# PEER top-16 candidate grid cut from 256 to 62 pairs per head, with new position decoding and a new layout of the vector scratch

A Trainium2 kernel in raw Bass, reviewed for correctness before it was run.

## The reference

~~~python
import jax, jax.numpy as jnp
from jax import lax
import numpy as np
D_MODEL = 1024
BATCH = 1
SEQ = 1024
DEPTH = 1
DEC_BATCH = 1
DEC_SEQ = 64
PAST_LEN = 1024
CHUNK = 64
WINDOW = 128
WINDOW_CHUNKS = WINDOW // CHUNK
HEAD_DIM = 64
ATTN_HEADS = 8
KV_HEADS = 2
ATTN_GROUP = ATTN_HEADS // KV_HEADS
RET_HEADS = 8
RET_HEAD_DIM = 64
ATTN_WIDTH = ATTN_HEADS * HEAD_DIM
KV_WIDTH = KV_HEADS * HEAD_DIM
RET_WIDTH = RET_HEADS * RET_HEAD_DIM
MIX_WIDTH = ATTN_WIDTH + RET_WIDTH
IN_WIDTH = ATTN_WIDTH + 2 * KV_WIDTH + 4 * RET_WIDTH
PEER_HEADS = 8
PEER_KEYS = 128
PEER_EXPERTS = PEER_KEYS * PEER_KEYS
PEER_QDIM = 256
PEER_HALF = PEER_QDIM // 2
PEER_TOPK = 16
PEER_BLOCK = 128
EPS = 1e-6
NEG_INF = -1e30
kernel_name = "hymba_swa_retention_peer_stream_step"
def rms_norm(x, g):
    xf = x.astype(jnp.float32)
    y = xf * lax.rsqrt(jnp.mean(xf * xf, axis=-1, keepdims=True) + EPS)
    return (y * g.astype(jnp.float32)).astype(x.dtype)
def alibi_slopes():
    return jnp.asarray(2.0 ** (-8.0 * np.arange(1, ATTN_HEADS + 1) / ATTN_HEADS), dtype=jnp.float32)
def retention_log_decay():
    return jnp.asarray(np.log(1.0 - 2.0 ** (-5.0 - np.arange(RET_HEADS))), dtype=jnp.float32)
def window_attention(q, k_buf, v_buf, pos0, sinks):
    B, T = q.shape[0], q.shape[1]
    L = min(T, CHUNK)
    NB = T // L
    LK = WINDOW + L
    qb = q.reshape(B, NB, L, KV_HEADS, ATTN_GROUP, HEAD_DIM)
    idx = jnp.arange(NB)[:, None] * L + jnp.arange(LK)[None, :]
    kb = k_buf[:, idx]
    vb = v_buf[:, idx]
    q_pos = pos0 + jnp.arange(T).reshape(NB, L)
    k_pos = pos0 - WINDOW + idx
    q_chunk = q_pos // CHUNK
    k_chunk = k_pos // CHUNK
    valid = ((k_pos[:, None, :] >= 0)
             & (k_chunk[:, None, :] <= q_chunk[:, :, None])
             & (k_chunk[:, None, :] >= q_chunk[:, :, None] - WINDOW_CHUNKS))
    dist = jnp.abs(q_pos[:, :, None] - k_pos[:, None, :]).astype(jnp.float32)
    slopes = alibi_slopes().reshape(KV_HEADS, ATTN_GROUP)
    s = jnp.einsum('bnqkgd,bnskd->bnkgqs', qb, kb).astype(jnp.float32) * (HEAD_DIM ** -0.5)
    s = s - slopes[None, None, :, :, None, None] * dist[None, :, None, None, :, :]
    s = jnp.where(valid[None, :, None, None, :, :], s, NEG_INF)
    sink = jnp.broadcast_to(
        sinks.astype(jnp.float32).reshape(KV_HEADS, ATTN_GROUP)[None, None, :, :, None, None],
        s.shape[:-1] + (1,))
    p = jax.nn.softmax(jnp.concatenate([s, sink], axis=-1), axis=-1)[..., :-1]
    o = jnp.einsum('bnkgqs,bnskd->bnqkgd', p.astype(vb.dtype), vb)
    return o.reshape(B, T, ATTN_WIDTH)
def retention(q, k, v, s0):
    f32 = jnp.float32
    B, T = q.shape[0], q.shape[1]
    L = min(T, CHUNK)
    NB = T // L
    qb = q.astype(f32).reshape(B, NB, L, RET_HEADS, RET_HEAD_DIM)
    kb = k.astype(f32).reshape(B, NB, L, RET_HEADS, RET_HEAD_DIM) * (RET_HEAD_DIM ** -0.5)
    vb = v.astype(f32).reshape(B, NB, L, RET_HEADS, RET_HEAD_DIM)
    lg = retention_log_decay()
    i = jnp.arange(L, dtype=f32)
    decay_intra = jnp.exp(jnp.abs(i[:, None] - i[None, :])[None] * lg[:, None, None])
    decay_in = jnp.exp((i + 1.0)[None, :] * lg[:, None])
    decay_out = jnp.exp((L - 1.0 - i)[None, :] * lg[:, None])
    decay_block = jnp.exp(L * lg)[None, :, None, None]
    scores = jnp.einsum('bnihd,bnjhd->bnhij', qb, kb) * decay_intra
    intra = jnp.einsum('bnhij,bnjhe->bnihe', scores, vb)
    kv = jnp.einsum('bnjhd,hj,bnjhe->nbhde', kb, decay_out, vb)
    def step(S, kv_n):
        return decay_block * S + kv_n, S
    s_final, s_prev = lax.scan(step, s0.astype(f32), kv)
    cross = jnp.einsum('bnihd,hi,nbhde->bnihe', qb, decay_in, s_prev)
    return (intra + cross).reshape(B, T, RET_HEADS, RET_HEAD_DIM), s_final
def head_norm(o, g):
    mu = jnp.mean(o, axis=-1, keepdims=True)
    var = jnp.mean(jnp.square(o - mu), axis=-1, keepdims=True)
    y = (o - mu) * lax.rsqrt(var + EPS)
    return y.reshape(o.shape[0], o.shape[1], RET_WIDTH) * g.astype(jnp.float32)
def peer(x, w_q, sub_keys, u_table, v_table):
    shape = x.shape
    xt = x.reshape(-1, D_MODEL)
    n_tok = xt.shape[0]
    pad = (-n_tok) % PEER_BLOCK
    xb = jnp.pad(xt, ((0, pad), (0, 0))).reshape(-1, PEER_BLOCK, D_MODEL)
    def block(xblk):
        q = (xblk @ w_q).reshape(PEER_BLOCK, PEER_HEADS, 2, PEER_HALF)
        s = jnp.einsum('thcd,hcnd->thcn', q, sub_keys).astype(jnp.float32)
        sv, si = lax.top_k(s, PEER_TOPK)
        cand = sv[:, :, 0, :, None] + sv[:, :, 1, None, :]
        cidx = si[:, :, 0, :, None] * PEER_KEYS + si[:, :, 1, None, :]
        cand = cand.reshape(PEER_BLOCK, PEER_HEADS, PEER_TOPK * PEER_TOPK)
        cidx = cidx.reshape(PEER_BLOCK, PEER_HEADS, PEER_TOPK * PEER_TOPK)
        top_s, pos = lax.top_k(cand, PEER_TOPK)
        expert = jnp.take_along_axis(cidx, pos, axis=-1)
        g = jax.nn.softmax(top_s, axis=-1)
        u = u_table[expert]
        hid = jax.nn.gelu(jnp.einsum('thkd,td->thk', u, xblk).astype(jnp.float32), approximate=False)
        v = v_table[expert]
        return jnp.einsum('thk,thkd->td', (g * hid).astype(xblk.dtype), v)
    out = lax.map(block, xb).reshape(-1, D_MODEL)[:n_tok]
    return out.reshape(shape)
def trunk_layer(x, k_cache, v_cache, s0, pos0, attn_norm_g, w_in, attn_sinks, ret_norm_g, w_out,
                ffn_norm_g, peer_w_q, peer_sub_keys, peer_u, peer_v):
    B, T = x.shape[0], x.shape[1]
    h = rms_norm(x, attn_norm_g)
    proj = h @ w_in
    splits = np.cumsum([ATTN_WIDTH, KV_WIDTH, KV_WIDTH, RET_WIDTH, RET_WIDTH, RET_WIDTH]).tolist()
    q_a, k_a, v_a, q_r, k_r, v_r, gate = jnp.split(proj, splits, axis=-1)
    k_buf = jnp.concatenate([k_cache.astype(x.dtype), k_a.reshape(B, T, KV_HEADS, HEAD_DIM)], axis=1)
    v_buf = jnp.concatenate([v_cache.astype(x.dtype), v_a.reshape(B, T, KV_HEADS, HEAD_DIM)], axis=1)
    o_a = window_attention(q_a, k_buf, v_buf, pos0, attn_sinks)
    o_r, s_new = retention(q_r.reshape(B, T, RET_HEADS, RET_HEAD_DIM),
                           k_r.reshape(B, T, RET_HEADS, RET_HEAD_DIM),
                           v_r.reshape(B, T, RET_HEADS, RET_HEAD_DIM), s0)
    o_r = head_norm(o_r, ret_norm_g) * jax.nn.silu(gate.astype(jnp.float32))
    mixed = jnp.concatenate([o_a, o_r.astype(x.dtype)], axis=-1)
    x = x + mixed @ w_out
    x = x + peer(rms_norm(x, ffn_norm_g), peer_w_q, peer_sub_keys, peer_u, peer_v)
    return x, k_buf[:, -WINDOW:], v_buf[:, -WINDOW:], s_new.astype(s0.dtype)
def setup_inputs(seed: int = 0) -> dict:
    key = jax.random.key(seed)
    ks = jax.random.split(key, 18)
    f32 = jnp.float32
    nrm = lambda k, shape, scale: jax.random.normal(k, shape, f32) * scale
    return {
        "x_prompt": nrm(ks[0], (BATCH, SEQ, D_MODEL), 1.0),
        "x_sample": nrm(ks[1], (DEC_BATCH, DEC_SEQ, D_MODEL), 1.0),
        "cache_attn_k": nrm(ks[2], (DEPTH, DEC_BATCH, WINDOW, KV_HEADS, HEAD_DIM), 1.0),
        "cache_attn_v": nrm(ks[3], (DEPTH, DEC_BATCH, WINDOW, KV_HEADS, HEAD_DIM), 1.0),
        "state_ret": nrm(ks[4], (DEPTH, DEC_BATCH, RET_HEADS, RET_HEAD_DIM, RET_HEAD_DIM), 1.0),
        "attn_norm_g": 1.0 + nrm(ks[5], (DEPTH, D_MODEL), 0.01),
        "w_in": nrm(ks[6], (DEPTH, D_MODEL, IN_WIDTH), D_MODEL ** -0.5),
        "attn_sinks": nrm(ks[7], (DEPTH, ATTN_HEADS), 0.5),
        "ret_norm_g": 1.0 + nrm(ks[8], (DEPTH, RET_WIDTH), 0.01),
        "w_out": nrm(ks[9], (DEPTH, MIX_WIDTH, D_MODEL), MIX_WIDTH ** -0.5),
        "ffn_norm_g": 1.0 + nrm(ks[10], (DEPTH, D_MODEL), 0.01),
        "peer_w_q": nrm(ks[11], (DEPTH, D_MODEL, PEER_HEADS * PEER_QDIM), D_MODEL ** -0.5),
        "peer_sub_keys": nrm(ks[12], (DEPTH, PEER_HEADS, 2, PEER_KEYS, PEER_HALF), PEER_HALF ** -0.5),
        "peer_u": nrm(ks[13], (DEPTH, PEER_EXPERTS, D_MODEL), D_MODEL ** -0.5),
        "peer_v": nrm(ks[14], (DEPTH, PEER_EXPERTS, D_MODEL), 0.5),
        "final_norm_g": 1.0 + nrm(ks[15], (D_MODEL,), 0.01),
    }
def reference(x_prompt, x_sample, cache_attn_k, cache_attn_v, state_ret, attn_norm_g, w_in, attn_sinks,
              ret_norm_g, w_out, ffn_norm_g, peer_w_q, peer_sub_keys, peer_u, peer_v, final_norm_g):
    yp, ys = x_prompt, x_sample
    bp = x_prompt.shape[0]
    kps, vps, sps, kss, vss, sss = [], [], [], [], [], []
    for l in range(DEPTH):
        params = (attn_norm_g[l], w_in[l], attn_sinks[l], ret_norm_g[l], w_out[l], ffn_norm_g[l],
                  peer_w_q[l], peer_sub_keys[l], peer_u[l], peer_v[l])
        zero_k = jnp.zeros((bp, WINDOW, KV_HEADS, HEAD_DIM), x_prompt.dtype)
        zero_s = jnp.zeros((bp, RET_HEADS, RET_HEAD_DIM, RET_HEAD_DIM), x_prompt.dtype)
        yp, kp, vp, sp = trunk_layer(yp, zero_k, zero_k, zero_s, 0, *params)
        ys, k_s, v_s, s_s = trunk_layer(ys, cache_attn_k[l], cache_attn_v[l], state_ret[l], PAST_LEN, *params)
        kps.append(kp); vps.append(vp); sps.append(sp)
        kss.append(k_s); vss.append(v_s); sss.append(s_s)
    y_prompt = rms_norm(yp, final_norm_g)
    y_sample = rms_norm(ys, final_norm_g)
    return (y_prompt, y_sample, jnp.stack(kps), jnp.stack(vps), jnp.stack(sps),
            jnp.stack(kss), jnp.stack(vss), jnp.stack(sss))
_drawn_inputs = setup_inputs
def setup_inputs(seed=0):
    import zlib
    import numpy as np
    out = dict(_drawn_inputs(seed))
    spreads = {}
    factors = {'attn_sinks': 77.236, 'ret_norm_g': 55.908, 'final_norm_g': 187.697, 'ffn_norm_g': 20.294}
    for name, (base, spread) in spreads.items():
        noise = np.random.default_rng([zlib.crc32(name.encode()), seed]).standard_normal(out[name].shape)
        drawn = base * np.exp(spread * noise) if base else spread * noise
        out[name] = __import__('jax').numpy.asarray(drawn.astype(out[name].dtype))
    for name, factor in factors.items():
        out[name] = (out[name] * factor).astype(out[name].dtype)
    return out
~~~

## The kernel before

This version passed the check below.

Parts that the change does not touch are left out, as marked.

~~~python
from contextlib import ExitStack
import numpy as np
import concourse.bass as bass
from concourse import mybir
ALU = mybir.AluOpType
ACT = mybir.ActivationFunctionType
F32 = mybir.dt.float32
I32 = mybir.dt.int32
U32 = mybir.dt.uint32
AX_X = mybir.AxisListType.X
P = 128
D = 1024
KC = D // P
CHUNK = 64
WINDOW = 128
HD = 64
HEADS = 8
KVH = 2
RH = 8
AW = HEADS * HD
KVW = KVH * HD
RW = RH * HD
IN_W = AW + 2 * KVW + 4 * RW
C_KA, C_VA = AW, AW + KVW
C_QR = AW + 2 * KVW
C_KR, C_VR, C_GT = C_QR + RW, C_QR + 2 * RW, C_QR + 3 * RW
PH = 8
NKEY = 128
TOPK = 16
HC = 2 * PH
EPS = 1e-6
SLOTS = PH * TOPK
PROMPT_BLOCKS = 8
NBLK = PROMPT_BLOCKS + 1
SAMPLE = PROMPT_BLOCKS
MASKED_DIST = 1e30 * 256
WCOLS = 512
N_IN, N_OUT, N_Q = -(-IN_W // WCOLS), D // WCOLS, 2 * PH * 128 // WCOLS
WRING = 3
EARLY = 4
UXBUF = 2
UBUF = 4
VBUF = 5
WTBUF = 2
WORK = 6144
RING = 15
QUADS_IN_RING = 4
def pieces():
    out = []
    for name, count, width in (("w_in", N_IN, IN_W), ("w_out", N_OUT, D), ("w_q", N_Q, 2 * PH * 128)):
        for p in range(count):
            whole = width - p * WCOLS < WCOLS
            out += [(name, p, half) for half in ((None,) if whole else (0, 1))]
    return out
W_PIECES = pieces()
PIECES = len(W_PIECES)
IN_PIECES = sum(name == "w_in" for name, _, _ in W_PIECES)
OUT_PIECES = sum(name == "w_out" for name, _, _ in W_PIECES)
EARLY_LOADS = 2 * EARLY + 2
def halves(name, p):
    return [(n, half) for n, (m, c, half) in enumerate(W_PIECES) if (m, c) == (name, p)]
SLOPES = [2.0 ** (-8.0 * (h + 1) / HEADS) for h in range(HEADS)]
def rows(b):
    return CHUNK if b == SAMPLE else P
def u_slots(b):
    return SLOTS // 2 if b == SAMPLE else SLOTS
def u_before(b):
    return SLOTS * b
def v_before(b):
    return P * b
def v_token(b, i):
    groups = rows(b) // 32
    return 32 * (i % groups) + i // groups
PHASES = [
    ([0], [], []),
    ([1, 2], [0], [(0, 0, 96)]),
# ... lines 77 to 85 left out
QUAD = 4
PIECE = 16
LEAD = 20
EXPERTS = NKEY * NKEY
# ... lines 90 to 95 left out
class Planner:
    def __init__(self):
        self.items, self.count, self.known, self.ended = [], 0, {}, None
    def gather(self, kind, b, k):
        self.items.append((kind, b, k))
        self.count += 1
        if self.ended and self.count >= self.ended[1] + LEAD:
            self.end()
    def end(self):
        if self.ended:
            self.items.append(("final", self.ended[0], 0))
            self.ended = None
    def u_row(self, b, k):
        if k == 0:
            self.items.append(("load", b, 0))
        self.gather("u", b, k)
        if k == u_slots(b) - 1:
            self.items.append(("weights", b, 0))
            self.known[b] = self.count
    def ready(self, b, q):
        return q > 0 or (b in self.known and self.count >= self.known[b] + LEAD)
    def quad(self, b, q):
        if q == 0:
# ... lines 119 to 125 left out
        if q == v_quads(b) - 1:
            self.ended = (b, self.count)
    def phase(self, us, vs, split, share):
        self.items = []
        u_left = [(b, k) for b in us for k in range(u_slots(b))]
        v_left = [(b, q) for b, first, end in vs for q in range(first // QUAD, end // QUAD)]
        n_u, n = len(u_left), len(u_left) + QUAD * len(v_left)
        begun = self.count
        while u_left or v_left:
            x = (self.count - begun + 1) / n
            due = n_u * (share * x / split if x < split else share + (1 - share) * (x - split) / (1 - split))
            if u_left and (n_u - len(u_left) < due or not v_left or not self.ready(*v_left[0])):
# ... lines 138 to 150 left out
PLAN = plan()
# ... lines 152 to 160 left out
class Pace:
    NORM, PIECE, ATTN, PEER = 6, 7.2, 55, 105
    BEGUN_PEER = (80, 81)
    SPARE = 6
    def __init__(self, blocks, items):
# ... lines 166 to 181 left out
        self.done = {"w_in": g * EARLY} if begun else {}
        self.width = {"norm1": self.NORM, "norm2": self.NORM, "attn": self.ATTN,
                      "peer": self.PEER, "w_in": self.PIECE, "w_out": self.PIECE, "w_q": self.PIECE}
        self.begun = begun
    def slot(self, step, n, part=0.0):
        at = self.base[step] + self.width[step] * (n - self.done.get(step, 0) + part)
        if step == "peer" and self.begun:
            at = self.base[step] + sum(self.BEGUN_PEER[:n]) + self.BEGUN_PEER[n] * part
        n = int(at / self.total * (self.slots - self.SPARE)) if self.slots else 0
        return max([n] + [end for start, end in self.floors if at >= start])
def shape_constants():
    q = np.arange(P)
    k = np.arange(-WINDOW, P)
    qc, kc = q // CHUNK, k // CHUNK
    valid = (kc[None, :] <= qc[:, None]) & (kc[None, :] >= qc[:, None] - WINDOW // CHUNK)
    dist = np.where(valid, np.abs(q[:, None] - k[None, :]), MASKED_DIST).astype(np.float32)
    lg = np.log(1.0 - 2.0 ** (-5.0 - np.arange(RH))).astype(np.float32).astype(np.float64)
    scale = HD ** -0.5
    j, i = np.arange(P)[:, None], np.arange(P)[None, :]
    seen = (j // CHUNK) <= (i // CHUNK)
    decay = np.zeros((P, 2, RH // 2, P))
# ... lines 203 to 214 left out
    iota = np.tile(np.arange(TOPK), (P, 1))
# ... lines 216 to 218 left out
CONST_WIDTHS = [WINDOW + P, RH * P, RH // 2 * P, 2 * RH, RH, TOPK, P]
def hymba_peer_program(nc, x_prompt, x_sample, cache_attn_k, cache_attn_v, state_ret, attn_norm_g, w_in,
# ... lines 221 to 226 left out
    def w_piece(n):
        name, p, half = W_PIECES[n]
        if half is None:
            return w_views[name][:, :, p * WCOLS:]
        return w_views[name][:, half * (KC // 2):(half + 1) * (KC // 2), p * WCOLS:(p + 1) * WCOLS]
# ... lines 232 to 235 left out
    x1_dram = nc.dram_tensor("x1_scratch", (NBLK, P, D), F32).ap()
    with ExitStack() as ctx:
        def sb(name, shape, dt=F32):
            return ctx.enter_context(nc.sbuf_tensor(name, shape, dt))
        def sem(name):
            return ctx.enter_context(nc.semaphore(name))
        const = sb("const", [P, sum(CONST_WIDTHS)])
        ends = np.cumsum(CONST_WIDTHS).tolist()
        cv = [const[:, e - w:e] for e, w in zip(ends, CONST_WIDTHS)]
# ... lines 245 to 262 left out
        def w_place(n):
            k = KC if W_PIECES[n][2] is None else KC // 2
            return wbuf[:, n % WRING, :].rearrange("p (k n) -> p k n", k=k)
        early = ring[:, 2:5, :].rearrange("p r n -> p (r n)")
        keys_nat = ring[:, 5:7, :].rearrange("p r (c d) -> p (r c) d", d=PH * 16)
        x_of = {0: ring[:, 0, :]}
        act_of = {0: ring[:, 1, :].rearrange("p (k t) -> p k t", t=P)}
        proj_of, pq_of = {0: early[:, 0:IN_W]}, {0: early[:, 0:HC * P]}
        for blocks, _, _ in PHASES[1:]:
            for g, b in enumerate(blocks):
                x_of[b], act_of[b] = x_in[:, g, :], actT[:, g]
                proj_of[b] = wide[:, g * IN_W:(g + 1) * IN_W]
                pq_of[b] = wide[:, g * HC * P:(g + 1) * HC * P]
        work = sb("work", [P, WORK])
        off = [0]
        def part(n):
            off[0] += n
            assert off[0] <= WORK
            return work[:, off[0] - n:off[0]]
        KW = WINDOW + P
        scores = part(HEADS * KW).rearrange("p (h k) -> p h k", h=HEADS)
        qT = part(AW).rearrange("p (j q) -> p j q", q=P)
        qrT = part(RW).rearrange("p (a q) -> p a q", q=P)
        krT = part(RW).rearrange("p (a q) -> p a q", q=P)
        qrTs = part(RW).rearrange("p (a q) -> p a q", q=P)
        k_dec = part(RW)
        gate_e = part(RW)
        retP = part(RH * P).rearrange("p (e a i) -> p e a i", e=2, a=RH // 2)
        off[0] = HEADS * KW
        probsT = part(HEADS * KW).rearrange("p (h s q) -> p h s q", h=HEADS, s=2)
        off[0] += 2 * RW
        centred = part(RW)
        squares = part(RW)
        probsT_0 = ring[:, 8, :].rearrange("p (h q) -> p h q", h=HEADS)
        g_rows = ring[0:KC, 10, 0:P]
        h2T_0 = ring[:, 9, :].rearrange("p (k t) -> p k t", t=P)
        off[0] = 0
        pqT = part(HC * P).rearrange("p (c t) -> p c t", t=P)
        sims = part(HC * NKEY).rearrange("p (c n) -> p c n", n=NKEY)
        top_f = part(HC * TOPK).rearrange("p (c k) -> p c k", k=TOPK)
        pos_f = part(2 * SLOTS).rearrange("p (s n) -> p s n", s=2)
        half_f = part(2 * SLOTS).rearrange("p (s n) -> p s n", s=2)
        expert_f = part(SLOTS)
        top_v = part(HC * TOPK).rearrange("p (c k) -> p c k", k=TOPK)
        best_v = part(PH * TOPK).rearrange("p (h k) -> p h k", k=TOPK)
        top_i = part(HC * TOPK).bitcast(U32).rearrange("p (c k) -> p c k", k=TOPK)
        best_p = part(PH * TOPK).bitcast(U32).rearrange("p (h k) -> p h k", k=TOPK)
        pos_u = part(2 * SLOTS).bitcast(U32).rearrange("p (s n) -> p s n", s=2)
        off[0] = 0
        cand = part(PH * TOPK * TOPK).rearrange("p (h n) -> p h n", h=PH)
        onehot = part(PH * TOPK * TOPK).rearrange("p (h k i) -> p h k i", h=PH, k=TOPK)
        junk = work[:, 0:D]
        cache_kT = sb("cache_kT", [P, WINDOW])
        kT_win = sb("kT_win", [P, WINDOW + P])
        v_prev = sb("v_prev", [P, KVW])
        cache_k = sb("cache_k", [P, KVW])
        cache_v = sb("cache_v", [P, KVW])
        state = sb("state", [P, RH // 2, 2 * HD])
        state_s = sb("state_s", [P, RH // 2, HD])
        state_p = sb("state_p", [P, RH // 2, HD])
        stats = sb("stats", [P, 8, HEADS])
        row_max, neg_max, sink_e, den, rden, r_sum, r_var, r_std = (stats[:, i, :] for i in range(8))
        norm_s = sb("norm_s", [P, 8])
        first_s = sb("first_s", [P, 8])
        g_stat = sb("g_stat", [P, 2, PH])
        u_idx = sb("u_idx", [P, UBUF, SLOTS], I32)
        v_idx = sb("v_idx", [P, VBUF, P], I32)
        v_num = v_idx[:, :, :].bitcast(F32)
        first_v = sb("first_v", [P, PIECE], I32)
        u_gate = sb("u_gate", [P, UBUF, SLOTS])
        hidden = sb("hidden", [P, SLOTS])
        weight = sb("weight", [P, SLOTS])
        weightT = sb("weightT", [P, WTBUF, P])
        spread = sb("spread", [P, 2 * PIECE * 32 + 31])
        x1_v = sb("x1_v", [P, D])
        fin_s = sb("fin_s", [P, 4])
        ps = ctx.enter_context(nc.psum_tensor("ps", [P, 8, 512], F32))
        B_UX, B_ACC = 4, 6
        B0_SCORES, B0_A, B0_B = 4, 6, 7
        ux_ps = ps[:, B_UX:B_UX + 2, :].rearrange("p a n -> p (a n)")
        first_in = sem("first_in")
        consts_in = sem("consts_in")
        gains_in = sem("gains_in")
        fin_in = sem("fin_in")
        cache_in = sem("cache_in")
        keys_in = sem("keys_in")
        x_landed = [sem(f"x_landed{g}") for g in range(3)]
        w_landed = [sem(f"w_landed{i}") for i in range(WRING)]
        x1_stored = [sem(f"x1_stored{g}") for g in range(3)]
        sample_packed = sem("sample_packed")
        x1_in = sem("x1_in")
        u_landed = [sem(f"u_landed{i}") for i in range(RING)]
        quad_landed = [sem(f"quad_landed{i}") for i in range(QUADS_IN_RING)]
        y_stored = sem("y_stored")
        side_stored = sem("side_stored")
# ... lines 358 to 398 left out
        class Threader:
            def __init__(self, item):
                self.item = item
            def phase(self, n):
                blocks, _, _ = PHASES[n]
                self.pace, self.todo, self.at = Pace(blocks, PLAN[n]), PLAN[n], 0
            def upto(self, n):
                while self.at < min(n, len(self.todo)):
                    self.item(*self.todo[self.at])
                    self.at += 1
            def step(self, name, n, part=0.0):
                self.upto(self.pace.slot(name, n, part))
            def rest(self):
                self.upto(len(self.todo))
        class Chain:
            def __init__(self, eng, own):
                self.eng, self.own, self.count, self.last = eng, own, {}, None
            def put(self, ins, signal=None):
                signal = signal or self.own
                ins.then_inc(signal, 1)
                self.count[signal.name] = self.count.get(signal.name, 0) + 1
                self.last = (signal, self.count[signal.name])
            def settle(self):
                self.eng.wait_ge(*self.last)
# ... lines 423 to 439 left out
        def _(sp):
# ... lines 441 to 457 left out
            def stream(blocks, ns):
                b0, G = blocks[0], len(blocks)
                for n in ns:
# ... lines 461 to 465 left out
                    if m == IN_PIECES + OUT_PIECES:
                        for g, b in enumerate(blocks):
                            T = rows(b)
# ... lines 469 to 477 left out
            def store_window_and_state(b):
                T = rows(b)
                sp.wait_ge(proj_ready, N_IN * NBLK)
                for c, old, dst_p, dst_s in ((C_KA, cache_k, new_k_prompt, new_k_sample),
                                             (C_VA, cache_v, new_v_prompt, new_v_sample)):
                    dst = (dst_s if b == SAMPLE else dst_p)[0, 0].rearrange("t h d -> t (h d)")
                    sp.dma_start(dst[WINDOW - T:WINDOW, :], proj_of[b][0:T, c:c + KVW]).then_inc(side_stored, 16)
                    if b == SAMPLE:
                        sp.wait_ge(cache_in, 64)
                        sp.dma_start(dst[0:WINDOW - T, :], old[T:WINDOW, :]).then_inc(side_stored, 16)
                sp.wait_ge(state_ready, b + 1)
                dst = (new_s_sample if b == SAMPLE else new_s_prompt)[0, 0].rearrange("(a e) d f -> e d a f", e=2)
                for e in range(2):
                    half = slice(HD * e, HD * e + HD)
                    src = state[half, :, half] if b == SAMPLE else state_p[half, :, :]
                    sp.dma_start(dst[e], src).then_inc(side_stored, 16)
            th = Threader(nothing)
            for n_phase, (blocks, _, _) in enumerate(PHASES):
                th.phase(n_phase)
                th.upto(1)
                G = len(blocks)
# ... lines 499 to 523 left out
                if blocks[-1] == SAMPLE:
# ... lines 525 to 527 left out
                    for buf, i, cols in ((u_idx, SAMPLE % UBUF, high), (u_gate, SAMPLE % UBUF, high),
                                         (u_x, SAMPLE % UXBUF, slice(0, D))):
                        width = cols.stop - cols.start
                        sp.dma_start(buf[high, i, 0:width], buf[low, i, cols]).then_inc(sample_packed, 16)
                th.rest()
            sp.wait_ge(y_stored, 16 * NBLK)
# ... lines 534 to 537 left out
        def _(pool):
# ... lines 539 to 549 left out
            for e in range(2):
                half = slice(HD * e, HD * e + HD)
                pool.dma_start(state_s[half, :, :], old[e]).then_inc(cache_in, 16)
            def gather(at, table, idx, landed, bound=None):
                if at >= RING:
                    kind, n = gathers[at - RING]
# ... lines 556 to 559 left out
                pool.indirect_dma_start(ring[:, at % RING, :], None, table,
                                        bass.IndirectOffsetOnAxis(ap=idx, axis=0), bounds_check=bound,
                                        oob_is_err=bound is None).then_inc(landed, 16)
            def item(kind, b, k):
                if kind == "u":
# ... lines 565 to 589 left out
        def _(act):
# ... lines 591 to 636 left out
            def final(v):
                T = rows(v)
# ... lines 639 to 645 left out
            def square_sum(b, g, ms, sd, sq):
                T = rows(b)
# ... lines 648 to 652 left out
                ch.put(nc.scalar.activation(norm_s[0:T, 4 + g:5 + g], norm_s[0:T, 2 + g:3 + g], ACT.Sqrt), sd)
            def scaled(b, dst, src, at):
                return nc.scalar.activation(dst, src, ACT.Copy, scale=at[0:rows(b), :])
            def four(bank, T):
# ... lines 657 to 662 left out
            def h_copied(g, b):
                T = rows(b)
# ... lines 665 to 671 left out
            def projected(blocks, chunks):
                G = len(blocks)
                for p in chunks:
                    for g, b in enumerate(blocks):
# ... lines 676 to 679 left out
                        T = rows(b)
# ... lines 681 to 690 left out
            for n_phase, (blocks, _, _) in enumerate(PHASES):
                th.phase(n_phase)
                G = len(blocks)
# ... lines 694 to 746 left out
                for g, b in enumerate(blocks):
                    if b == 0:
                        continue
                    T = rows(b)
# ... lines 751 to 812 left out
                for g, b in enumerate(blocks):
                    if b == 0:
                        continue
                    T = rows(b)
# ... lines 817 to 824 left out
                def query_copied(b, i, bank):
                    T = rows(b)
                    act.wait_ge(pq_tr, N_Q * b + i + 1)
                    ch.put(copy(pqT[:, 4 * i:4 * i + 4, 0:T], four(bank, T)), pqT_ready)
                def sims_copied(b, i, bank):
                    T = rows(b)
# ... lines 831 to 883 left out
        def _(dve):
# ... lines 885 to 902 left out
            def dot(u, k):
                n = u_before(u) + k
                if k == 0:
                    dve.wait_ge(ux_ready, u + 1)
                    if u:
                        dve.wait_ge(weight_ready, u)
                row = await_u(dve, n)
                ch.put(v_.tensor_tensor_reduce(out=row, in0=row, in1=ux_ps, scale=1.0, scalar=0.0,
                                               op0=ALU.mult, op1=ALU.add, accum_out=hidden[:, k:k + 1]), dots_done)
# ... lines 912 to 927 left out
            def final(v):
                T = rows(v)
# ... lines 930 to 938 left out
            def root(b, g, sq, ms, sd, signal=None):
                T = rows(b)
# ... lines 941 to 951 left out
            def per_head(ap, T, n):
                return ap[0:T, :].unsqueeze(2).broadcast_to([T, HEADS, n])
            def top16(values, best, where, T, count, tick, arrival=nothing):
                for half in range(2):
                    out = slice(8 * half, 8 * half + 8)
# ... lines 957 to 982 left out
            for n_phase, (blocks, _, _) in enumerate(PHASES):
                th.phase(n_phase)
                G = len(blocks)
# ... lines 986 to 998 left out
                for g, b in enumerate(blocks):
                    T = rows(b)
# ... lines 1001 to 1043 left out
                    ch.settle()
                    ch.put(v_.tensor_scalar(r_sum[0:T, :], r_sum[0:T, :], 1.0 / HD, None, ALU.mult))
                    ch.settle()
                    ch.put(v_.tensor_tensor(cen, o_ps, per_head(r_sum, T, HD), ALU.subtract), or_read)
                    ch.settle()
                    ch.put(v_.tensor_tensor(sq, cen, cen, ALU.mult))
                    ch.settle()
                    ch.put(v_.tensor_reduce(r_var[0:T, :], sq, AX_X, ALU.add))
                    ch.settle()
                    ch.put(v_.tensor_scalar(r_var[0:T, :], r_var[0:T, :], 1.0 / HD, EPS, ALU.mult, ALU.add), var_ready)
                    def state_moved():
                        dve.wait_ge(kv_done, b + 1)
                        for e in range(2):
                            half = slice(HD * e, HD * e + HD)
                            ch.put(v_.tensor_tensor(
                                state[half, :, half], state[half, :, half],
                                gblk[half, 1 if b == SAMPLE else 0, :].unsqueeze(2).broadcast_to([HD, RH // 2, HD]),
                                ALU.mult))
                        ch.settle()
                        last_prompt = b + 1 == SAMPLE
                        for e in range(2):
                            half = slice(HD * e, HD * e + HD)
                            kv = ps[half, 3 if b else B0_B, :].rearrange("p (a f) -> p a f", a=RH // 2)[:, :, half]
                            dst = state_p[half, :, :] if last_prompt else state[half, :, half]
                            ch.put(v_.tensor_tensor(dst, state[half, :, half], kv, ALU.add),
                                   state_ready if e and not last_prompt else None)
                        if last_prompt:
                            dve.wait_ge(cache_in, 64)
                            ch.settle()
                            for e in range(2):
                                half = slice(HD * e, HD * e + HD)
                                ch.put(v_.tensor_copy(state[half, :, half], state_s[half, :, :]),
                                       state_ready if e else None)
                    def gated():
                        dve.wait_ge(gate_done, b + 1)
                        ch.put(v_.tensor_tensor(gate_e[0:T, :], gate_e[0:T, :], g_ret[0:T, :], ALU.mult))
                    def free_rows():
                        if b:
                            dve.wait_ge(mix_tr, 2 * b)
                    def retained(signal):
                        dve.wait_ge(sd_ready, b + 1)
                        ch.put(v_.reciprocal(r_std[0:T, :], r_std[0:T, :]))
                        ch.settle()
                        ch.put(v_.tensor_tensor(cen, cen, per_head(r_std, T, HD), ALU.mult))
                        ch.settle()
                        ch.put(v_.tensor_tensor(h_nat[0:T, AW:AW + RW], centred[0:T, :], gate_e[0:T, :], ALU.mult),
                               signal)
                    def attended(signal):
                        dve.wait_ge(exp_ready, b + 1)
                        ch.put(v_.tensor_tensor(den[0:T, :], den[0:T, :], sink_e[0:T, :], ALU.add))
                        ch.settle()
                        ch.put(v_.reciprocal(rden[0:T, :], den[0:T, :]))
# ... lines 1096 to 1098 left out
                        ch.put(v_.tensor_tensor(h_nat[0:T, 0:AW].rearrange("p (h d) -> p h d", h=HEADS),
                                                ps[0:T, 3 if b else B0_SCORES, :].rearrange("p (h d) -> p h d", h=HEADS),
                                                per_head(rden, T, HD), ALU.mult), signal)
                    if b == 0:
                        gated()
                        free_rows()
                        attended(None)
                        retained(mixed_ready)
                        state_moved()
                    else:
# ... lines 1109 to 1111 left out
                        free_rows()
                        retained(None)
                        attended(mixed_ready)
                for p in range(N_OUT):
                    for g, b in enumerate(blocks):
                        m = p * G + g
                        th.step("w_out", p * G, (G + g + 1) / 2)
                        T = rows(b)
                        dve.wait_ge(out_done, N_OUT * b0 + m + 1)
                        x = x_of[b][0:T, p * WCOLS:(p + 1) * WCOLS]
                        ch.put(v_.tensor_tensor(x, x, ps[0:T, 2 + m % 2, 0:WCOLS], ALU.add), x1_ready)
                        if b == 0:
                            cols = slice(p * WCOLS, (p + 1) * WCOLS)
                            dve.wait_ge(gains_in, 16)
                            ch.settle()
                            ch.put(v_.tensor_tensor(h_nat[:, cols], x, g_ffn[:, cols], ALU.mult), gained)
                if b0 == 0:
                    dve.wait_ge(sq2_ready, 1)
                    ch.put(v_.tensor_scalar(first_s[:, 5:6], first_s[:, 4:5], 1.0 / D, EPS, ALU.mult, ALU.add), ms2_ready)
                    dve.wait_ge(sd2_ready, 1)
                    ch.put(v_.reciprocal(first_s[:, 7:8], first_s[:, 6:7]), rms2_known)
                    ch.settle()
                    ch.put(v_.scalar_tensor_tensor(out=u_x[:, 0, :], in0=x_of[0], scalar=first_s[:, 7:8], in1=g_ffn[:],
                                                   op0=ALU.mult, op1=ALU.mult), h2_ready)
                for g, b in enumerate(blocks):
                    if b == 0:
                        continue
                    th.step("norm2", g)
                    T = rows(b)
                    root(b, g, sq2_ready, ms2_ready, sd2_ready)
                    ch.settle()
                    if b >= UXBUF:
                        dve.wait_ge(h2_tr, 2 * (b - UXBUF + 1))
                        dve.wait_ge(ux_ready, b - UXBUF + 1)
                    ch.put(v_.scalar_tensor_tensor(out=u_x[0:T, b % UXBUF, :], in0=x_of[b][0:T, :],
                                                   scalar=norm_s[0:T, 6 + g:7 + g], in1=g_ffn[0:T, :],
                                                   op0=ALU.mult, op1=ALU.mult), h2_ready)
                if b0 == 0:
                    norm_1(following)
                for g, b in enumerate(blocks):
                    T = rows(b)
                    th.step("peer", g, 0.1)
                    ticks = [0]
                    def tick():
                        ticks[0] += 1
                        if ticks[0] % 4 == 0:
                            th.step("peer", g, 0.1 + 0.6 * ticks[0] / (5 * (HC + PH)))
                    def arrival(c):
                        if c % 4 == 0:
                            dve.wait_ge(sims_ready, 4 * b + (4 if b == 0 else c // 4 + 1))
                    if b >= UBUF:
                        dve.wait_ge(dots_done, u_before(b - UBUF) + u_slots(b - UBUF))
                        dve.wait_ge(weight_ready, b - UBUF + 1)
                    for h0, h1 in ((0, PH // 2), (PH // 2, PH)) if b == 0 else ((0, PH),):
                        H, c0, c1, e0, e1 = h1 - h0, 2 * h0, 2 * h1, TOPK * h0, TOPK * h1
                        top16(sims[:, c0:c1, :], top_v[:, c0:c1, :], top_i[:, c0:c1, :], T, 2 * H, tick,
                              arrival)
                        ch.settle()
                        ch.put(v_.tensor_copy(top_f[0:T, c0:c1, :], top_i[0:T, c0:c1, :]))
                        if G == 2 and g == 0:
                            dve.wait_ge(sims_done, N_Q * (b + 1) + N_Q)
                        pair = top_v[0:T, c0:c1, :].rearrange("p (h s) k -> p h s k", s=2)
                        shape = [T, H, TOPK, TOPK]
                        ch.put(v_.tensor_tensor(cand[0:T, h0:h1].rearrange("p h (i j) -> p h i j", i=TOPK),
                                                pair[:, :, 0, :].unsqueeze(3).broadcast_to(shape),
                                                pair[:, :, 1, :].unsqueeze(2).broadcast_to(shape), ALU.add))
                        top16(cand[:, h0:h1, :], best_v[:, h0:h1, :], best_p[:, h0:h1, :], T, H, tick)
                        ch.settle()
                        bh = best_v[0:T, h0:h1, :]
                        ch.put(v_.tensor_copy(g_stat[0:T, 0, h0:h1], best_v[0:T, h0:h1, 0]))
                        flat_p = best_p[0:T, h0:h1, :].rearrange("p h k -> p (h k)")
                        ch.put(v_.tensor_scalar(pos_u[0:T, 0, e0:e1], flat_p, 4, None, ALU.logical_shift_right))
                        ch.put(v_.tensor_scalar(pos_u[0:T, 1, e0:e1], flat_p, TOPK - 1, None, ALU.bitwise_and))
                        ch.settle()
                        ch.put(v_.tensor_tensor(bh, bh, g_stat[0:T, 0, h0:h1].unsqueeze(2).broadcast_to([T, H, TOPK]),
                                                ALU.subtract), gdiff_ready if h1 == PH else None)
                        ch.put(v_.tensor_copy(pos_f[0:T, :, e0:e1], pos_u[0:T, :, e0:e1]))
                        if g:
                            experts_turned(b - 1)
                        for s in range(2):
                            th.step("peer", g, 0.75 + 0.05 * s)
                            ch.settle()
                            hot4 = onehot[0:T, h0:h1]
                            hot = hot4.rearrange("p h k i -> p (h k) i")
                            wide_shape = [T, e1 - e0, TOPK]
                            ch.put(v_.tensor_tensor(hot, iota16[0:T].unsqueeze(1).broadcast_to(wide_shape),
                                                    pos_f[0:T, s, e0:e1].unsqueeze(2).broadcast_to(wide_shape),
                                                    ALU.is_equal))
                            ch.settle()
                            num = top_f[0:T, c0:c1, :].rearrange("p (h s) k -> p h s k", s=2)[:, :, s, :]
                            ch.put(v_.tensor_tensor(hot4, hot4, num.unsqueeze(2).broadcast_to(shape), ALU.mult))
                            ch.settle()
                            ch.put(v_.tensor_reduce(half_f[0:T, s, e0:e1], hot, AX_X, ALU.add))
                        ch.settle()
                        ch.put(v_.scalar_tensor_tensor(out=expert_f[0:T, e0:e1], in0=half_f[0:T, 0, e0:e1],
                                                       scalar=float(NKEY), in1=half_f[0:T, 1, e0:e1], op0=ALU.mult,
                                                       op1=ALU.add))
                        ch.settle()
                        ch.put(v_.tensor_copy(u_idx[0:T, b % UBUF, e0:e1], expert_f[0:T, e0:e1]),
                               expert_ready if h1 == PH else first_experts)
                    bv = best_v[0:T, :, :]
                    th.step("peer", g, 0.9)
                    dve.wait_ge(gexp_ready, b + 1)
                    ch.put(v_.tensor_reduce(g_stat[0:T, 0, :], bv, AX_X, ALU.add))
                    ch.settle()
                    ch.put(v_.reciprocal(g_stat[0:T, 1, :], g_stat[0:T, 0, :]))
                    ch.settle()
                    ch.put(v_.tensor_tensor(u_gate[0:T, b % UBUF, :].rearrange("p (h k) -> p h k", h=PH), bv,
                                            g_stat[0:T, 1, :].unsqueeze(2).broadcast_to([T, PH, TOPK]), ALU.mult),
                           expert_ready)
                    if b == 0:
                        experts_turned(0)
                th.rest()
        @block.tensor
        def _(pe):
            def item(kind, b, k):
                if kind == "v" and k % QUAD == QUAD - 1:
                    quad(b, k // QUAD)
                elif kind == "weights":
                    pe.wait_ge(weight_ready, b + 1)
                    pe.transpose(ps[:, B_UX, 0:P], weight[:], ident).then_inc(weight_tr, 1)
            def quad(v, q):
# ... lines 1234 to 1238 left out
                if q == v_quads(v) // 2:
                    T = rows(v)
# ... lines 1241 to 1245 left out
                for c in range(2):
                    for i, (t, tile) in enumerate(zip(tokens, tiles)):
                        j = 32 * (t // 32)
                        at = 32 * ((QUAD * q + i) % (2 * PIECE)) + 31 - t % 32
                        mm = pe.matmul(ps[j:j + 32, B_ACC + c, :], spread[:, at:at + 32],
                                       tile[:, 512 * c:512 * c + 512], start=(t % 32 == 0),
                                       stop=(t % 32 == 31), skip_group_check=True)
                mm.then_inc(summed, 1)
            def transposed(bank, T, src, count, signal, width=P):
                for c in range(count):
                    mm = pe.transpose(ps[0:width, bank, c * P:c * P + T], src(c), ident[0:T, 0:T])
                mm.then_inc(signal, 1)
            def h_transposed(g, b, free, count):
                T = rows(b)
                th.step("norm1", g, 0.5)
                pe.wait_ge(x_landed[place(b)], 16 * len(sharing(b)))
                if b:
                    pe.wait_ge(hT_ready, 2 * b)
                    pe.wait_ge(free, count)
                for i in range(2):
                    transposed(i, T, lambda c: x_of[b][0:T, (4 * i + c) * P:(4 * i + c + 1) * P], 4, h_tr)
            def project(blocks, grp, chunks):
                G = len(blocks)
# ... lines 1269 to 1274 left out
            def products(grp, name, p, blocks, free, signal):
                G = len(blocks)
                parts = halves(name, p)
                for i, (n, half) in enumerate(parts):
                    last = i == len(parts) - 1
                    for g, b in enumerate(blocks):
# ... lines 1281 to 1286 left out
                        w = w_place(n)
                        ks = range(KC) if half is None else range(half * (KC // 2), (half + 1) * (KC // 2))
                        for k in ks:
                            if k == ks[len(ks) // 2]:
                                th.step(name, p * G, (i * G + g + 0.5) / len(parts))
                            rowsT = h2T_0 if b == 0 and name == "w_q" else act_of[b]
                            mm = pe.matmul(ps[0:T, 2 + m % 2, 0:w.shape[-1]], rowsT[:, k, 0:T], w[:, k - ks[0], :],
                                           start=(k == 0), stop=(k == KC - 1), skip_group_check=True)
                        if last:
# ... lines 1296 to 1303 left out
            for n_phase, (blocks, _, _) in enumerate(PHASES):
                th.phase(n_phase)
                G = len(blocks)
# ... lines 1307 to 1379 left out
                for g, b in enumerate(blocks):
                    if b == 0:
                        continue
                    T = rows(b)
# ... lines 1384 to 1473 left out
                for g, b in enumerate(blocks):
                    if b == 0:
                        continue
                    T = rows(b)
# ... lines 1478 to 1555 left out
_INS = ["x_prompt", "x_sample", "cache_attn_k", "cache_attn_v", "state_ret", "attn_norm_g", "w_in", "attn_sinks",
        "ret_norm_g", "w_out", "ffn_norm_g", "peer_w_q", "peer_sub_keys", "peer_u", "peer_v", "final_norm_g"]
_OUTS = [(1, 1024, D), (1, CHUNK, D), (1, 1, WINDOW, KVH, HD), (1, 1, WINDOW, KVH, HD), (1, 1, RH, HD, HD),
         (1, 1, WINDOW, KVH, HD), (1, 1, WINDOW, KVH, HD), (1, 1, RH, HD, HD)]
def kernel(**inputs):
# ... lines 1561 to 1565 left out
    for name, a in feeds:
        arrays[f"in_{name}_dram"] = a
        args.append(nc.dram_tensor(f"in_{name}_dram", a.shape, mybir.dt.from_np(a.dtype), kind="ExternalInput").ap())
    for i, shape in enumerate(_OUTS):
        args.append(nc.dram_tensor(f"out_{i}_dram", shape, F32, kind="ExternalOutput").ap())
# ... lines 1571 to 1574 left out
~~~

## The change

The second top-16 of the PEER router only needs pairs of sorted keys that can still be among the sixteen largest sums. The grid is therefore cut to a staircase: 16 columns for row 0, 8 for rows 1 and 2, 4 for rows 3 and 4, and 2 for rows 5 to 15. The max, index and replace passes then scan 62 values per head instead of 256. The flat position is turned back into row and column with shifts, clamps and fused multiply-adds, in scratch that the smaller `cand` leaves free.

~~~diff
--- before.py
+++ after.py
@@ -27,8 +27,10 @@
 PH = 8
 NKEY = 128
 TOPK = 16
 HC = 2 * PH
+PAIR_ROWS = ((0, 1, 16), (1, 2, 8), (3, 2, 4), (5, 11, 2))
+PAIRS = sum(count * width for _, count, width in PAIR_ROWS)
 EPS = 1e-6
 SLOTS = PH * TOPK
 PROMPT_BLOCKS = 8
 NBLK = PROMPT_BLOCKS + 1
@@ -306,11 +308,13 @@
         top_v = part(HC * TOPK).rearrange("p (c k) -> p c k", k=TOPK)
         best_v = part(PH * TOPK).rearrange("p (h k) -> p h k", k=TOPK)
         top_i = part(HC * TOPK).bitcast(U32).rearrange("p (c k) -> p c k", k=TOPK)
         best_p = part(PH * TOPK).bitcast(U32).rearrange("p (h k) -> p h k", k=TOPK)
-        pos_u = part(2 * SLOTS).bitcast(U32).rearrange("p (s n) -> p s n", s=2)
         off[0] = 0
-        cand = part(PH * TOPK * TOPK).rearrange("p (h n) -> p h n", h=PH)
+        cand = part(PH * PAIRS).rearrange("p (h n) -> p h n", h=PH)
+        steps_u = part(3 * SLOTS).bitcast(U32).rearrange("p (s n) -> p s n", s=3)
+        steps_f = part(2 * SLOTS).rearrange("p (s n) -> p s n", s=2)
+        off[0] = PH * TOPK * TOPK
         onehot = part(PH * TOPK * TOPK).rearrange("p (h k i) -> p h k i", h=PH, k=TOPK)
         junk = work[:, 0:D]
         cache_kT = sb("cache_kT", [P, WINDOW])
         kT_win = sb("kT_win", [P, WINDOW + P])
@@ -1171,22 +1175,43 @@
                         if G == 2 and g == 0:
                             dve.wait_ge(sims_done, N_Q * (b + 1) + N_Q)
                         pair = top_v[0:T, c0:c1, :].rearrange("p (h s) k -> p h s k", s=2)
                         shape = [T, H, TOPK, TOPK]
-                        ch.put(v_.tensor_tensor(cand[0:T, h0:h1].rearrange("p h (i j) -> p h i j", i=TOPK),
-                                                pair[:, :, 0, :].unsqueeze(3).broadcast_to(shape),
-                                                pair[:, :, 1, :].unsqueeze(2).broadcast_to(shape), ALU.add))
+                        ch.settle()
+                        at = 0
+                        for i0, count, width in PAIR_ROWS:
+                            some = [T, H, count, width]
+                            dst = cand[0:T, h0:h1, at:at + count * width].rearrange("p h (i j) -> p h i j", i=count)
+                            ch.put(v_.tensor_tensor(dst, pair[:, :, 0, i0:i0 + count].unsqueeze(3).broadcast_to(some),
+                                                    pair[:, :, 1, 0:width].unsqueeze(2).broadcast_to(some), ALU.add))
+                            at += count * width
                         top16(cand[:, h0:h1, :], best_v[:, h0:h1, :], best_p[:, h0:h1, :], T, H, tick)
                         ch.settle()
                         bh = best_v[0:T, h0:h1, :]
                         ch.put(v_.tensor_copy(g_stat[0:T, 0, h0:h1], best_v[0:T, h0:h1, 0]))
                         flat_p = best_p[0:T, h0:h1, :].rearrange("p h k -> p (h k)")
-                        ch.put(v_.tensor_scalar(pos_u[0:T, 0, e0:e1], flat_p, 4, None, ALU.logical_shift_right))
-                        ch.put(v_.tensor_scalar(pos_u[0:T, 1, e0:e1], flat_p, TOPK - 1, None, ALU.bitwise_and))
+                        by8, by4, by2 = (steps_u[0:T, i, e0:e1] for i in range(3))
+                        row, col = (pos_f[0:T, s, e0:e1] for s in range(2))
+                        low, high = (steps_f[0:T, s, e0:e1] for s in range(2))
+                        for shifted, bits in ((by8, 3), (by4, 2), (by2, 1)):
+                            ch.put(v_.tensor_scalar(shifted, flat_p, bits, None, ALU.logical_shift_right))
                         ch.settle()
                         ch.put(v_.tensor_tensor(bh, bh, g_stat[0:T, 0, h0:h1].unsqueeze(2).broadcast_to([T, H, TOPK]),
                                                 ALU.subtract), gdiff_ready if h1 == PH else None)
-                        ch.put(v_.tensor_copy(pos_f[0:T, :, e0:e1], pos_u[0:T, :, e0:e1]))
+                        ch.put(v_.tensor_scalar(row, by8, -1.0, 0.0, ALU.add, ALU.max))
+                        ch.settle()
+                        ch.put(v_.scalar_tensor_tensor(out=row, in0=by4, scalar=-5.0, in1=row, op0=ALU.add, op1=ALU.max))
+                        ch.settle()
+                        ch.put(v_.scalar_tensor_tensor(out=row, in0=by2, scalar=-15.0, in1=row, op0=ALU.add, op1=ALU.max))
+                        ch.settle()
+                        ch.put(v_.tensor_scalar(low, row, 1.0, 2.0, ALU.min, ALU.mult))
+                        ch.put(v_.scalar_tensor_tensor(out=high, in0=row, scalar=5.0, in1=row, op0=ALU.min, op1=ALU.add))
+                        ch.settle()
+                        ch.put(v_.scalar_tensor_tensor(out=low, in0=row, scalar=3.0, in1=low, op0=ALU.min, op1=ALU.add))
+                        ch.settle()
+                        ch.put(v_.scalar_tensor_tensor(out=low, in0=low, scalar=2.0, in1=high, op0=ALU.mult, op1=ALU.add))
+                        ch.settle()
+                        ch.put(v_.scalar_tensor_tensor(out=col, in0=low, scalar=-2.0, in1=flat_p, op0=ALU.mult, op1=ALU.add))
                         if g:
                             experts_turned(b - 1)
                         for s in range(2):
                             th.step("peer", g, 0.75 + 0.05 * s)
~~~

## The check

The check is the build for the chip, then a run in the instruction-level simulator with its race detector on. The run must end, and the outputs must be finite and agree with the reference within bounds. The ways it can end:

A. it passes
B. a data race: two accesses to the same memory (SBUF, PSUM or DRAM) that nothing orders, a PSUM bank conflict among them
C. a semaphore race: a wait that different increments can meet, or an increment or clear that is not ordered with a wait and can change what the wait sees
D. deadlock or hang: instructions wait on each other for ever, whether the build finds the cycle, the simulator stops, or the run times out
E. NaN or inf turns up in an output or on the way
F. wrong values: finite, but they differ from the reference by more than the check allows
G. a read of memory that was never written or still holds another tile's data, or an access out of bounds
H. the build refuses the kernel: no space, an operand or instruction that the hardware rules do not allow, or a check of the builder such as low-precision accumulation
I. the chip stops the program with an error

## The review, before the run

**Pruning.** Both lists come out of `top16` sorted. A pair (i, j) has at least (i+1)(j+1)−1 pairs that are no smaller. The needed row widths are 16, 8, 5, 4, 3, 2, 2, 2, then 1. `PAIR_ROWS` gives 16, 8, 8, 4, 4, then 2 for eleven rows, so it covers them. The size is 16+16+8+22 = 62, and the four adds write all 62. Order stays row-major, so ties fall as before.

**Row decode.** Row starts are 0, 16, 24, 32, 36, 40, 42, …, 60.
- `by8-1` clamped at 0 gives 0, 0, 1, 2 for p < 32.
- `by4-5` gives 3 at p=32, 4 at p=36, and at most 2 below 32.
- `by2-15` gives 5 at p=40, 6 at p=42, 15 at p=60, and at most 4 below 40.
- The maximum of the three is the row everywhere.

**Column decode.** The start computed is 8·min(r,1)+4·min(r,3)+2·min(r,5)+2r. For r=0..6 that is 0, 16, 24, 32, 36, 40, 42, and each later row adds 2. `col` is then right.

**Dtypes.** The shifts stay uint32 to uint32, as before. The arithmetic mixes uint32 inputs with fp32 outputs. The Trainium skill's VectorE page says integer operands are converted to fp32 and are exact below 2^24; these values are at most 61. The negative immediates therefore act in fp32.

**Order on VectorE.** Each dependent step has `ch.settle()` between it and its producer. `low` and `high` both read a settled `row` and are settled before they are combined. In-place `row` and `low` use identical patterns. `col` is settled at the head of the `s` loop.

**Space.** `cand` takes work[0:496), `steps_u` [496:880), `steps_f` [880:1136). `onehot` is put back at 2048. `pos_f`, `top_f` and `best_p` do not move. For block 0, halves `e0:e1` are 0:64 and 64:128 and do not collide.

**Overlap with `pqT` [0:2048).**
- Block 0 waits for all four `sims_ready` before its first half.
- Later blocks reach `4*b+4` at c=12.
- With two blocks, `dve.wait_ge(sims_done, N_Q * (b + 1) + N_Q)` comes before the first `cand` write.
- TensorE has therefore finished with `pqT` before `steps_u` is written.

**Counts.** `gdiff_ready`, `expert_ready` and `first_experts` get the same increments as before. The new puts go only to the chain's own semaphore, whose count follows them. No new cross-engine wait appears, so a deadlock has no source here.

**Least trusted place.** `junk = work[:, 0:D]` covers [0:1024), hence all of `steps_u`, all of `low`, and the first 16 words of `high`. It is probably the output of ScalarE's sum of squares.

Before the change, VectorE's last use of that range was the `cand` top-16, which precedes the `gdiff_ready` increment. ScalarE must wait for that to take the gate exponentials. Now `by8`, `by4`, `by2`, `low` and `high` live on after `gdiff_ready`.

If the next group's first square follows the last block's exponential with no wait on `expert_ready`, and no late item waits on VectorE, it is unordered with these reads. Block 0 into group [1, 2] is safe, because `norm_1(following)` runs before the peer step. The boundary after [1, 2] is the exposed one: its late plan items are value gathers, not dots. ScalarE's waits there are not shown. Later `qT` writes are safe because `ms_ready` from VectorE comes first.

**Builder.** Patterns have at most partition plus three dims, as before. The max scan over 62 values uses the same form as over 256.

The arithmetic and local ordering close. The `junk` overlap stays open and carries most of the doubt.

Chances: A 0.56, B 0.31, C 0.01, D 0.02, E 0.01, F 0.04, G 0.01, H 0.03, I 0.01.

Forecast: A

## The result

The version failed with a data race.

~~~text
RaceCondition: Single-core race (core 0)
WRITE(work) without proper synchronization with prior op READ(work) which is DVE instruction #838, but this WRITE is only synchronized with DVE instructions through #837.
Prior Instruction I-11493 : DVE TensorScalarPtr out=[dt.float32@work_set+4352:[[6144, 128], [1, 128]]] in=[dt.uint32@work_set+496:[[6144, 128], [1, 128]], -1, 0] op0=AluOpType.add reverse0=False op1=AluOpType.max reverse1=False apply_transpose=False is_tensor_scalar_addr=False is_scalar_tensor_tensor=False is_tensor_tensor_scan=False negate_second_output=False  update:S[vec_step]++1
Current Instruction I-9441 : ACT Activation wait:S[spread_ready]>=7 out=[dt.float32@work_set:[[6144, 128], [1, 1024]], dt.float32@norm_s_set:[[8, 128], [1, 1]]] in=[dt.float32@x_in_set:[[2048, 128], [1, 1024]], 0, 1, 0] func=ActivationFunctionType.Square  update:S[sq1_ready]++1
~~~

## The repair

A later version passed the same check. Against the failing version:

~~~diff
--- before.py
+++ after.py
@@ -305,18 +305,19 @@
         pos_f = part(2 * SLOTS).rearrange("p (s n) -> p s n", s=2)
         half_f = part(2 * SLOTS).rearrange("p (s n) -> p s n", s=2)
         expert_f = part(SLOTS)
         top_v = part(HC * TOPK).rearrange("p (c k) -> p c k", k=TOPK)
         best_v = part(PH * TOPK).rearrange("p (h k) -> p h k", k=TOPK)
         top_i = part(HC * TOPK).bitcast(U32).rearrange("p (c k) -> p c k", k=TOPK)
         best_p = part(PH * TOPK).bitcast(U32).rearrange("p (h k) -> p h k", k=TOPK)
         off[0] = 0
         cand = part(PH * PAIRS).rearrange("p (h n) -> p h n", h=PH)
+        off[0] = D
         steps_u = part(3 * SLOTS).bitcast(U32).rearrange("p (s n) -> p s n", s=3)
         steps_f = part(2 * SLOTS).rearrange("p (s n) -> p s n", s=2)
         off[0] = PH * TOPK * TOPK
         onehot = part(PH * TOPK * TOPK).rearrange("p (h k i) -> p h k i", h=PH, k=TOPK)
         junk = work[:, 0:D]
         cache_kT = sb("cache_kT", [P, WINDOW])
         kT_win = sb("kT_win", [P, WINDOW + P])
         v_prev = sb("v_prev", [P, KVW])
         cache_k = sb("cache_k", [P, KVW])
~~~

## Why

**The overlap.** After `off[0] = 0` the failing version places `cand` at work columns [0:496). `steps_u` follows at [496:880) and `steps_f` at [880:1136). The line `junk = work[:, 0:D]` names [0:1024) of the same tensor. So `by8`, `by4`, `by2`, all of `low` and the first 16 columns of `high` lie inside `junk`.

**The two instructions.** The prior one reads uint32 at `work_set+496`, adds -1, takes the max with 0 and writes `work_set+4352`. Column 4352 is the start of `pos_f` (`pqT` 2048, `sims` 2048, `top_f` 256). This is therefore `ch.put(v_.tensor_scalar(row, by8, -1.0, 0.0, ALU.add, ALU.max))`.

Its width of 128 columns rules out block 0, which works in halves of 64. Its 128 partitions rule out the 64-row sample block. It belongs to one of the prompt blocks after block 0.

The current one is a ScalarE Square. It writes `work_set` columns [0:1024), reads the first slot of `x_in`, puts its sum in `norm_s` and signals `sq1_ready`. It is the first norm of a later group, and the squares it writes land in `junk`.

**Why the order stops one instruction short.** In VectorE's code the instruction just before the `row` step is the subtract on `bh`, which signals `gdiff_ready if h1 == PH else None`. There is no other instruction between the two. The tool says the Square is ordered with VectorE "through #837", and the reader of `by8` is #838.

So ScalarE's knowledge of VectorE ends at the subtract. That fits ScalarE waiting on `gdiff_ready` for the gate exponentials and then going on to the next norm. The Square's own wait, `spread_ready` at 7, adds no later VectorE instruction.

**Why the old version was clean.** `cand` also overlapped `junk`, but its last use is in the second `top16`, before the subtract. What lived on after the subtract lay outside, among it `pos_u` at [5760:6016), `pos_f` from 4352 and `onehot` from 2048. The new decoding added scratch that outlives `gdiff_ready`, and the new layout put it in the columns that `cand` gave up.

**The repair.** The one added line is `off[0] = D`. It moves `steps_u` to [1024:1408) and `steps_f` to [1408:1664). Both now start past `junk` and end before `onehot` at 2048. Of the pair grid and its decode scratch, only `cand` remains in [0:1024), and it is dead before the subtract that orders ScalarE. The Square and the decode no longer share a byte, so this is a cure and does not merely quiet the checker. No wait or signal was changed.

The staircase, the decoding arithmetic and the settles are the same in the failing and the passing version, so none of them is at fault.

**What is not settled.** The message does not name the group. ScalarE's waits around the norm are left out, so the path by `gdiff_ready` is read from VectorE's code and the numbers 837 and 838. The later steps in the same columns (`by4`, `by2`, `low`, part of `high`) stand in the same position, but the run stopped at the first pair. Making ScalarE wait on a later VectorE signal before the Square would also order the two; not run.

## On a chip

It could do harm on a chip: if the Square ran early it could overwrite `by8` and its neighbours before they are read, and the decoded rows, columns and expert numbers could be wrong, depending on timing. The Trainium skill's architecture page says engines run in parallel, synchronise only through semaphores, and that unsynchronised access to the same memory is a real hazard. No chip run is shown.

## The review in hindsight

The review named the cause and then chose another letter. Its "Least trusted place" found that `junk` covers `steps_u` and `low`, that the last old use of that range came before `gdiff_ready`, and that the new scratch lives on after it. The report shows this mechanism.

The step that went wrong is the weighing at the end. The closing sentences, "The arithmetic and local ordering close. The `junk` overlap stays open and carries most of the doubt", are right; the "Forecast: A" that follows them is not. It left A at 0.56 on the chance that a wait among ScalarE's lines that are left out would order the Square. No printed line gave such a wait.

The old layout argued against one. Every `work` buffer that the printed router code used after a block's subtract lay outside [0:1024), among them `pos_u` at 5760, `pos_f` at 4352, `onehot` at 2048. No printed VectorE use in the old version needed a wait later than `gdiff_ready` for `junk`, so a passing old version was no evidence that one existed. The change touched no wait that could have added it.

Its exclusion of block 0 agrees with the 128-column access in the report.

## What to carry to other kernels

When a change puts new scratch into columns that another buffer has given up, list every name that aliases those columns and the signal after which each other engine may write there. A range that is safe for data dead before a signal is not thereby safe for data that lives past it. That the old version passed shows order at most up to its own last use of the range. If no line orders the longer life, the overlap has to end or an order has to be added, for instance by moving the scratch or adding a wait, and the new place or wait needs the same check.
